# A change to a kernel

A Trainium2 kernel in raw Bass. Each change is traced through the code before it is run; then its result is given, and at the end why.

## The inputs

From the reference program:

~~~python
D_MODEL = 1024
BATCH = 1
SEQ = 256
DEPTH = 2
N_A = DEPTH // 2
N_B = DEPTH - N_A
N_META = 16
POOL_WINDOWS = (2, 4, 8, 16)
N_POOL_GROUPS = len(POOL_WINDOWS)
POOL_GROUP_DIM = D_MODEL // N_POOL_GROUPS
MAX_WINDOW = max(POOL_WINDOWS)
N_HEADS = 8
QK_NOPE_DIM = 128
QK_ROPE_DIM = 64
V_HEAD_DIM = 128
Q_LORA_RANK = 384
KV_LORA_RANK = 256
ROPE_THETA = 10000.0
ATTN_SCALE = (QK_NOPE_DIM + QK_ROPE_DIM) ** -0.5
Q_BLOCK = 128
N_EXPERT_GROUPS = 4
EXPERTS_PER_GROUP = 8
N_EXPERTS = N_EXPERT_GROUPS * EXPERTS_PER_GROUP
TOP_K_IN_GROUP = 2
D_EXPERT = 256
MOE_GROUP_ROWS = 256
RMS_EPS = 1e-6
NEG_INF = -1e30
D_FF = 2816
NORM_EPS = 1e-6
NSA_HEADS = 8
NSA_KV_HEADS = 2
NSA_GROUP = NSA_HEADS // NSA_KV_HEADS
NSA_HEAD_DIM = 64
CMP_BLOCK = 32
CMP_STRIDE = 16
SEL_BLOCK = 64
SEL_TOPK = 16
WINDOW = 512
FORCE_SCORE = 1e4
SSD_HEADS = 16
SSD_HEAD_DIM = 64
SSD_D_INNER = SSD_HEADS * SSD_HEAD_DIM
SSD_GROUPS = 2
SSD_STATE = 128
SSD_CONV = 4
SSD_CHUNK = 128
SSD_NORM_EPS = 1e-5
def setup_inputs(seed=0):
    out = dict(first_inputs(seed))
    for name, value in second_inputs(seed + 1).items():
        if name != "x":
            out[name + "_2"] = value
    return out
def setup_inputs(seed=0):
    import zlib
    import numpy as np
    out = dict(_drawn_inputs(seed))
    spreads = {}
    factors = {'b_q_norm': 3.362,
     'router_g_bias': 3.202,
     'a_cmp_pe_k_2': 191.128,
     'a_cmp_pe_v_2': 8.0,
     'c_w1_2': 8.0,
     'c_w2_2': 8.0,
     'c_ln_b_2': 5.739,
     'c_k_k_2': 7.438}
    for name, (base, spread) in spreads.items():
        noise = np.random.default_rng([zlib.crc32(name.encode()), seed]).standard_normal(out[name].shape)
        drawn = base * np.exp(spread * noise) if base else spread * noise
        out[name] = __import__('jax').numpy.asarray(drawn.astype(out[name].dtype))
    for name, factor in factors.items():
        out[name] = (out[name] * factor).astype(out[name].dtype)
    return out
~~~

## The kernel

This version passes the check below. Parts that the changes do not touch are left out, as marked.

~~~python
import math
from contextlib import ExitStack
import numpy as np
# ... lines 4 to 9 stand in the diff
P = 128
D = 1024
KT = D // P
SEQ = 256
N_META = 16
L1 = SEQ + N_META
Q_TILES_1 = [(0, 128), (128, 128), (256, 16)]
NEG = -1e30
EPS = [1e-6, 1e-5, 64e-5, 4e-6]
POOL_G = 4
POOL_WINDOWS = (2, 4, 8, 16)
HEADS = 8
NOPE = 128
ROPE = 64
# ... lines 24 to 27 left out
N_GROUPS = 4
PER_GROUP = 8
N_EXP = N_GROUPS * PER_GROUP
TURNS = N_EXP // 4
D_EXP = 256
CAP = 32
# ... lines 34 to 37 left out
HD = 64
CMP_BLOCK = 32
CMP_STRIDE = 16
N_CMP = (SEQ - CMP_BLOCK) // CMP_STRIDE + 1
SSD_HEADS = 16
SSD_GROUPS = 2
# ... lines 44 to 50 left out
RC = 32
# ... lines 52 to 57 left out
C_ID, C_ONE, C_CAUSAL, C_TRI, C_ROT, C_HEAD = 0, 128, 256, 384, 512, 640
C_COS, C_SIN = 768, 768 + L1
C_CMPM = C_SIN + L1
# ... lines 61 to 68 stand in the diff
def constants():
    c = np.zeros((P, C_END), np.float32)
# ... lines 71 to 88 left out
    tc = np.arange(RC)
    c[:, C_RWK:C_RWK + RC] = (p[:, None] % RC) < tc[None, :]
# ... lines 91 to 98 stand in the diff
def pool_counts():
    t = np.arange(L1)
# ... lines 101 to 103 left out
UNIT = 2048
# ... lines 105 to 136 left out
def pack_ffn(gate, up, down):
    g, u = (np.asarray(w).reshape(KT, P, FF_T, P).transpose(2, 1, 0, 3).reshape(FF_T, P, KT * P) for w in (gate, up))
    gu = np.concatenate([g, u], axis=2)
# ... lines 140 to 142 left out
def pack_experts(gate, up, down):
    g, u = (np.asarray(w).reshape(TURNS, 4, KT, P, D_EXP).transpose(0, 2, 3, 1, 4) for w in (gate, up))
# ... lines 145 to 154 stand in the diff
    first = [np.concatenate([i[f"a_cmp_w1_{kind}_2"][0].reshape(CMP_BLOCK, HD, HD).transpose(1, 0, 2).reshape(HD, -1)] * 2) for kind in "kv"]
    rows = [np.concatenate([i[f"a_cmp_pe_{kind}_2"][0].T] * 2) for kind in "kv"]
    second = [np.concatenate([i[f"a_cmp_w2_{kind}_2"][0]] * 2) for kind in "kv"]
    return np.concatenate([w.reshape(-1) for w in first]), np.concatenate(rows + second, axis=1).reshape(-1)
# ... lines 159 to 165 stand in the diff
    MOE_ORDER += _next[0:4] + [("dn", 4 * _i + n) for n in range(4)] + _next[4:]
def unit_order():
# ... lines 168 to 212 left out
    for layer in range(2):
# ... lines 214 to 237 left out
        self.sem = nc.alloc_semaphore(name)
# ... lines 239 to 242 left out
    def at(self, n):
        return self.sem, self.base + n
    def one(self):
        self.given += 1
        return self.sem, 1
# ... lines 248 to 257 left out
        self.units, at = [], {}
# ... lines 259 to 272 left out
        self.slot, self.before, self.turn = [], [], []
        used, turns = [s - SLOTS for s in range(SLOTS)], [0] * (SLOTS + EXTRA)
        for u, (name, _, _, _) in enumerate(self.units):
# ... lines 276 to 284 left out
    def take(self, name, i=0):
        assert self.units[self.taken][:2] == (name, i), (self.units[self.taken], name, i)
        self.taken += 1
        return self.taken - 1
# ... lines 289 to 292 left out
    def buf(self, u):
        _, _, rows, n = self.units[u]
        if self.slot[u] < SLOTS:
            return self.W[0:rows, self.slot[u], 0:n]
        return self.extra[0:rows, self.slot[u] - SLOTS, 0:n]
# ... lines 298 to 313 left out
        self.xn = nc.alloc_sbuf_tensor("xn", [P, KT, L1], F32)
        self.sq = nc.alloc_sbuf_tensor("sq", [P, KT, L1], F32)
        self.rs = nc.alloc_sbuf_tensor("rs", [P, 2, L1], F32)
        self.cst = nc.alloc_sbuf_tensor("cst", [P, C_END], F32)
        self.vec = nc.alloc_sbuf_tensor("vec", [P, VEC_ROWS], F32)
        self.stream = Stream(nc, ins)
        self.ps = nc.alloc_psum_tensor("ps", [P, 8, 512], F32)
        self.small = nc.alloc_sbuf_tensor("small", [P, 8], F32)
        self.eps = nc.alloc_sbuf_tensor("eps", [P, len(EPS)], F32)
        self.dve_step, self.act_step = Signal(nc, "dve_step"), Signal(nc, "act_step")
    def sig(self, name):
        if name not in self.signals:
            self.signals[name] = self.spare.pop() if self.spare else Signal(self.nc, name)
        return self.signals[name].begin()
# ... lines 328 to 333 left out
    def fullest(self, engine, count):
        return engine.value_load(count[0:1, 0:1], min_val=0, max_val=L1)
    def con(self, at, n=P):
        return self.cst[:, at:at + n]
    def col(self, name, i=0, n=1):
        at = VEC_AT[name] + i
        return self.vec[:, at:at + n]
# ... lines 341 to 343 left out
def rms_norm(K, src, dst, gain, eps=1e-6, add_to=None, factor=1.0):
# ... lines 345 to 347 left out
    squared_a, squared_v = K.sig("squared"), K.sig("squared_v")
    summed, rooted, scaled, inverse = K.sig("summed"), K.sig("rooted"), K.sig("scaled"), K.sig("inverse")
# ... lines 350 to 383 left out
        self.name, self.x, self.store, self.T, self.token_tiles, self.by, self.after, self.onto = name, x, store, T, tiles, by, after, onto
# ... lines 385 to 393 left out
        self.K, self.group = K, group
        self.loads = [(g, b) for g in group for b in range(len(g.loads))]
    def run(self, before={}, banks=8):
        K, nc, S = self.K, self.K.nc, self.K.stream
        made = K.sig("lin_made")
# ... lines 399 to 439 left out
            def take(eng, by):
                for n, (i, (at, cw, tile)) in enumerate(tiles):
                    g, b = self.loads[i]
                    if g.by != by:
                        continue
                    if g.onto is not None:
                        eng.wait_ge(*done[id(g.onto)])
                    eng.wait_ge(*made.at(n + 1))
                    c = g.loads[b][0]
                    if g.token_tiles:
                        last = g.store(tile, c, cw, K.ps[0:g.token_tiles[tile][1], n % banks, 0:cw])
                    else:
                        last = g.store((c + at) // P, K.ps[0:cw, n % banks, 0:g.T])
                    last.then_inc(*stored[by].one())
# ... lines 454 to 462 left out
    nc, I = K.nc, K.ins
# ... lines 464 to 476 left out
def pool_mixer(K):
    nc, I = K.nc, K.ins
    gt = KT // POOL_G
    with ExitStack() as ctx:
        pad = max(POOL_WINDOWS)
        run = ctx.enter_context(nc.sbuf_tensor("run", [P, 2, KT, pad + L1], F32))
        S = K.stream
# ... lines 484 to 487 left out
        made, stored = K.sig("tile_made"), K.sig("tile_stored")
# ... lines 489 to 517 left out
        def _(pe):
            pe.wait_ge(*S.arrived(w_unit))
            for g in range(POOL_G):
                pe.wait_ge(*pooled.at(g + 1))
                for m in range(gt):
# ... lines 523 to 525 left out
                    mm.then_inc(*made.one())
def first_of(dve, K, mask, score, top):
    nc, n = K.nc, mask.shape[2]
    iota = K.con(C_IOTA + 8 - n, n).rearrange("p (a n) -> p a n", a=1).to_broadcast([P, 3, n])
# ... lines 530 to 547 stand in the diff
            u = S.take(f"moe_{what}_{layer}", j)
            if what == "gu":
                gu[j] = u
                S.free(u, gu_done.at(j + 1))
# ... lines 552 to 559 stand in the diff
            S.advance(sp)
        @block.tensor
# ... lines 562 to 568 stand in the diff
        @block.scalar
# ... lines 570 to 651 stand in the diff
        do(v.reduce_max(S(8, 9), G, AX))
# ... lines 653 to 666 stand in the diff
        do(v.scalar_tensor_tensor(out=S(24, 32), in0=S(40, 48), scalar=NEG, in1=S(24, 32), op0=ALU.mult, op1=ALU.add))
        do(v.reduce_max(S(11, 12), S(24, 32), AX))
        v.tensor_tensor(S(56, 57), S(11, 12), S(10, 11), ALU.subtract).then_inc(*ex.one())
# ... lines 670 to 711 stand in the diff
    hidT = sb("slot_hidT", [P, 2, ET, P])
    yt = sb("slot_y", [P, 2, D])
    s = lambda name: Signal(nc, f"slot_{name}_{layer}")
    sel_made, gated_made, x_made, xg_a, xg_v = s("sel"), s("gated"), s("x_made"), s("xg_a"), s("xg_v")
# ... lines 716 to 725 stand in the diff
                    pe.wait_ge(xg_v.sem, i)
# ... lines 727 to 735 stand in the diff
            pe.wait_ge(xg_v.sem, min(i + 2, TURNS))
# ... lines 737 to 739 left out
        def gate_up(i, ks):
            for k in ks:
                pe.wait_ge(*S.arrived(gu[KT * i + k]))
# ... lines 743 to 747 left out
                mm.then_inc(gu_done.sem, 1)
        def turn_hidden(i):
            pe.wait_ge(hid_made.sem, i + 1)
            pe.wait_ge(xg_a.sem, min(i + 2, TURNS))
            for m in range(ET):
                mm = nc.tensor.transpose(K.ps[:, 2, m * P:(m + 1) * P], hid[:, i % 2, m * P:(m + 1) * P], K.con(C_ID))
# ... lines 754 to 762 stand in the diff
                    for j in range(4):
                        R = slice(j * CAP, (j + 1) * CAP)
# ... lines 765 to 780 stand in the diff
            gate_up(i, (0, 1))
# ... lines 782 to 796 left out
            if i:
# ... lines 798 to 842 stand in the diff
                v.tensor_tensor(hid[:, (i - 1) % 2], sil[:, (i - 1) % 2], K.ps[:, (i - 1) % 2, D_EXP:2 * D_EXP], ALU.mult).then_inc(hid_made.sem, 1)
                dve.wait_ge(hid_turned.sem, i)
                v.tensor_copy(hidT[:, (i - 1) % 2], K.ps[:, 2, 0:ET * P].rearrange("p (m c) -> p m c", m=ET)).then_inc(hidT_made.sem, 1)
# ... lines 846 to 865 stand in the diff
    silu_made, gated = sg("silu_made"), sg("gated")
    gate_up_ready = lambda i, j: (gu_made.sem, 3 * i + j + 1) if j < 3 else gu_done.at(KT * (i + 1))
# ... lines 868 to 873 stand in the diff
        pe.wait_ge(copied.sem, 1)
        def gate_up(i, j):
            e = 4 * i + j
            if e:
                pe.wait_ge(hid_made.sem, ET * e)
# ... lines 879 to 891 left out
        for n, (i, half, j, m) in enumerate(downs):
# ... lines 893 to 898 left out
            for k in range(ET):
# ... lines 900 to 903 left out
                if n % 16 == 15:
                    mm.then_inc(dn_done.sem, 1)
            if n % 16 < 15:
                mm.then_inc(d_made.sem, 1)
    def scalar(act):
        for e in range(N_EXP):
            act.wait_ge(*gate_up_ready(*divmod(e, 4)))
            for m in range(ET):
# ... lines 912 to 918 stand in the diff
            for m in range(ET):
                dve.wait_ge(silu_made.sem, ET * e + m + 1)
                nc.vector.tensor_tensor(sil[:, e % 2, m], sil[:, e % 2, m], K.ps[:, 7, 0:L1], ALU.mult).then_inc(gated.sem, 1)
                dve.wait_ge(gated.sem, ET * e + m + 1)
                nc.vector.tensor_tensor(hid[:, e % 4, m], sil[:, e % 2, m], K.ps[:, 2 + m, 0:L1], ALU.mult).then_inc(hid_made.sem, 1)
        for n, (i, half, j, m) in enumerate(downs):
# ... lines 925 to 953 left out
def mla_heads(K, oT):
    nc, S = K.nc, K.stream
# ... lines 956 to 961 left out
    with ExitStack() as ctx:
        def sb(name, shape):
            return ctx.enter_context(nc.sbuf_tensor(name, shape, F32))
# ... lines 965 to 968 left out
        turn, latr = sb("mla_turn", [P, L1]), sb("lat_root", [P, 2, L1])
# ... lines 970 to 972 left out
        rs = K.rs[:, 1]
# ... lines 974 to 976 left out
        hk_made, hq_made, sq_made, summed, rooted = K.sig("hk_made"), K.sig("hq_made"), K.sig("squared"), K.sig("summed"), K.sig("rooted")
# ... lines 978 to 981 left out
        s_made, s_ready, e_made, p_ready = K.sig("s_made"), K.sig("s_ready"), K.sig("e_made"), K.sig("p_ready")
# ... lines 983 to 1168 left out
        def _(dve):
# ... lines 1170 to 1213 left out
            for u in range(n + 3):
                if u < n:
# ... lines 1216 to 1218 left out
                    ps, to = K.ps[:, u % 2], Sc[:, u % 3]
# ... lines 1220 to 1252 left out
def final_norm(K):
    nc = K.nc
    rms_norm(K, K.h[:], K.xn[:], K.col("final_norm", 0, KT))
    with nc.Block() as block:
# ... lines 1257 to 1263 stand in the diff
        self.made, self.squared, self.inverse = K.sig("out_made"), K.sig("out_rooted"), K.sig("out_inverse")
        self.scaled_v, self.scaled_a, self.turned = K.sig("out_scaled_v"), K.sig("out_scaled_a"), K.sig("out_turned")
# ... lines 1266 to 1270 left out
    def tensor(self, pe):
        nc, K = self.K.nc, self.K
        for t in range(2):
            pe.wait_ge(*self.scaled_v.at(t + 1))
            pe.wait_ge(*self.scaled_a.at(t + 1))
            for k in range(KT):
                mm = nc.tensor.transpose(K.ps[:, k // 2, k % 2 * SEQ + t * P:k % 2 * SEQ + (t + 1) * P], self.y[:, t, k * P:(k + 1) * P], K.con(C_ID))
                if t == 1 and k % 2 == 1:
                    mm.then_inc(*self.turned.one())
    def scalar(self, act):
        nc, K = self.K.nc, self.K
        eps = EPS.index(self.grow * 1e-6)
        for t in range(2):
            act.wait_ge(*self.made.at(t + 1))
            link(act, K.act_step, nc.scalar.activation(self.junk[:, t].rearrange("p (b n) -> p b n", b=2), self.bank(t), ACT.Square, accum_out=self.ss[:, 0, t:t + 1]))
            nc.scalar.activation(self.ss[:, 1, t:t + 1], self.ss[:, 0, t:t + 1], ACT.Sqrt, bias=K.eps[:, eps:eps + 1],
                                 scale=self.grow / D).then_inc(*self.squared.one())
            act.wait_ge(*self.inverse.at(t + 1))
            nc.scalar.activation(self.y[:, t, 512:], self.bank(t)[:, 1], ACT.Copy, scale=self.ss[:, 2, t:t + 1]).then_inc(*self.scaled_a.one())
    def vector(self, dve):
        nc, K = self.K.nc, self.K
        for t in range(2):
            dve.wait_ge(*self.squared.at(t + 1))
            nc.vector.reciprocal(self.ss[:, 2, t:t + 1], self.ss[:, 1, t:t + 1]).then_inc(*self.inverse.one())
            dve.wait_ge(*self.inverse.at(t + 1))
            nc.vector.tensor_scalar(self.y[:, t, 0:512], self.bank(t)[:, 0], self.ss[:, 2, t:t + 1], None, ALU.mult).then_inc(*self.scaled_v.one())
        for k in range(KT):
            dve.wait_ge(*self.turned.at(k // 2 + 1))
            nc.vector.scalar_tensor_tensor(out=K.h[:, k, 0:SEQ], in0=K.ps[:, k // 2, k % 2 * SEQ:(k % 2 + 1) * SEQ], scalar=self.gain[:, k:k + 1],
                                           in1=K.h[:, k, 0:SEQ], op0=ALU.mult, op1=ALU.add)
def ffn(K, name, g_in, g_out):
    nc, S = K.nc, K.stream
# ... lines 1303 to 1305 left out
    with ExitStack() as ctx:
        def sb(label, shape, dt=F32):
            return ctx.enter_context(nc.sbuf_tensor(f"{label}_{K.next()}", shape, dt))
        high, low = sb("ffn_wh", [P, parts, UNIT], F32R), sb("ffn_wl", [P, parts, UNIT], F32R)
# ... lines 1310 to 1312 left out
        sil, hid = sb("ffn_sil", [P, 2, SEQ]), sb("ffn_hid", [P, 2, SEQ])
        sq = K.sq[:, :, 0:SEQ]
        rs = K.rs[:, 1, 0:SEQ]
        x_high, x_split, squared, summed = K.sig("x_high"), K.sig("x_split"), K.sig("squared"), K.sig("squares_added")
        totalled, rooted = K.sig("summed"), K.sig("rooted")
# ... lines 1318 to 1322 left out
        last = len(FF_ORDER) - 1
# ... lines 1324 to 1450 left out
def nsa_ssd(K, gain, post_gain):
    nc = K.nc
    X = K.xn[:, :, 0:SEQ]
    xk = lambda k: X[:, k]
    xt = lambda k, t0, tn: X[:, k, t0:t0 + tn]
    with ExitStack() as outer:
        joined = outer.enter_context(nc.sbuf_tensor("joined", [P, 2, 512 + SSD_INNER], F32))
        with ExitStack() as ctx:
            def sb(name, shape):
                return ctx.enter_context(nc.sbuf_tensor(name, shape, F32))
# ... lines 1461 to 1464 left out
            with ExitStack() as inner:
                qkv = inner.enter_context(nc.sbuf_tensor("qkv", [P, 8, SEQ], F32))
                xbc = inner.enter_context(nc.sbuf_tensor("xbc", [P, XBC // P, SEQ], F32))
# ... lines 1468 to 1473 left out
        def turn(m):
            for j in range(2):
                for t in range(2):
                    at = (2 * m + j) * P
                    mm = nc.tensor.transpose(K.ps[:, m % 4, (2 * j + t) * P:(2 * j + t + 1) * P], joined[:, t, at:at + P], K.con(C_ID))
            return mm
        project_joined(K, turn, lambda feat, m: feat[:, 2 * m:2 * m + 2], (512 + SSD_INNER) // P, "ab_out", post_gain)
def branches(K, X, qkv, tv, xbc, z, cv, rows, dta, acs, joined):
    nc, S = K.nc, K.stream
    scale = HD ** -0.5
# ... lines 1484 to 1488 left out
    half = CMP_STRIDE
# ... lines 1490 to 1496 left out
        def sb(name, shape):
            return ctx.enter_context(nc.sbuf_tensor(name, shape, F32))
# ... lines 1499 to 1508 left out
        misc, first = S.take("cmp_misc"), [S.take("cmp_w1", j) for j in range(2)]
# ... lines 1510 to 1519 left out
        gated, conv_done = K.sig("gated"), K.sig("pooled")
        s_made, s_ready, e_made = K.sig("s_made"), K.sig("s_ready"), K.sig("e_made")
# ... lines 1522 to 1798 left out
    nc, S = K.nc, K.stream
    with ExitStack() as ctx:
        feat = ctx.enter_context(nc.sbuf_tensor(f"feat_{K.next()}", [P, n, SEQ], F32))
        made, taken, unit_done = K.sig("tile_made"), K.sig("tile_stored"), K.sig("unit_done")
# ... lines 1803 to 1848 left out
        def sb(name, shape):
            return ctx.enter_context(nc.sbuf_tensor(name, shape, F32))
# ... lines 1851 to 1855 left out
        ms = sb("ssd_ms", [P, 2, SSD_GROUPS, 2])
        made, taken = K.sig("tile_made"), K.sig("tile_stored")
# ... lines 1858 to 1905 left out
        made, s_ready, e_made, ready = K.sig("s_made"), K.sig("s_ready"), K.sig("e_made"), K.sig("p_ready")
# ... lines 1907 to 1991 left out
        def sb(name, shape):
            return ctx.enter_context(nc.sbuf_tensor(name, shape, F32))
# ... lines 1994 to 2019 left out
        def turn(m):
            at = K.ps[:, m % 4].rearrange("p (a q s t) -> p a s q t", a=2, q=4, s=2)
            for s in range(2):
                for a in range(2):
                    mm = nc.tensor.transpose(at[:, a, s], y[:, 2 * m + s, a * P:(a + 1) * P], K.con(C_ID))
            return mm
# ... lines 2026 to 2030 left out
        def sb(name, shape):
            return ctx.enter_context(nc.sbuf_tensor(name, shape, F32))
# ... lines 2033 to 2054 left out
        def vector(dve):
            nc.vector.tensor_tensor(xx[:, :, 1:], X[:, :, 0:SEQ - 1], X[:, :, 1:], ALU.subtract)
            link(dve, K.dve_step, nc.vector.tensor_scalar(xx[:, :, 0:1], X[:, :, 0:1], -1.0, None, ALU.mult))
            for i in MIX_ORDER:
                for kt in range(KT):
                    last = nc.vector.scalar_tensor_tensor(out=mix[i][:, kt], in0=xx[:, kt], scalar=K.col("c_mu_2", 8 * i + kt),
                                                          in1=X[:, kt], op0=ALU.mult, op1=ALU.add)
                last.then_inc(*mix_made.one())
        project.run(before={"vector": vector})
def rwkv_factors(K, mix_v, v, r, k, sg, a, kk, ar, cl):
    nc, S = K.nc, K.stream
# ... lines 2066 to 2070 left out
        kk_in, squared, summed, rooted = K.sig("s_ready"), K.sig("squared"), K.sig("summed"), K.sig("rooted")
# ... lines 2072 to 2116 left out
            def take(c):
                return nc.scalar.copy(v[:, c], K.ps[:, 4 + c % 4, 0:QW])
# ... lines 2119 to 2179 left out
    made, masked = K.sig("tile_made"), K.sig("tile_stored")
# ... lines 2181 to 2243 left out
        made, taken = K.sig("tile_made"), K.sig("tile_stored")
# ... lines 2245 to 2297 left out
        S, Sd = (room2[:, j * KT * HD:(j + 1) * KT * HD].rearrange("p (f i) -> p f i", i=HD) for j in range(2))
# ... lines 2299 to 2377 left out
def rwkv_output(K, y, v, low, g, bon, tmp):
    nc, S = K.nc, K.stream
    n = 4 * N_RC
    with ExitStack() as ctx:
        def sb(name, shape):
            return ctx.enter_context(nc.sbuf_tensor(name, shape, F32))
        st = sb("rw_st", [P, 4, n, 1])
        sq_in, sq_done, scaled = K.sig("exp_asked"), K.sig("exp_done"), K.sig("gated")
        g_made, g_taken = K.sig("lin_made"), K.sig("lin_stored_s")
        unit = S.take("ln_rows")
# ... lines 2388 to 2451 left out
def second_block(K):
    for layer in range(2):
        gain = lambda j: K.col("norm_gains_2", (6 * layer + j) * KT, KT)
# ... lines 2455 to 2461 left out
    K = Core(nc, ins)
    load_all(K)
    first_block(K)
    second_block(K)
    store_tokens(K, out)
# ... lines 2467 to 2477 stand in the diff
       "w_gate", "w_up", "w_down", "final_norm", "norm_gains_2", "ffn1_w_gate_2", "ffn1_w_up_2", "ffn1_w_down_2",
# ... lines 2479 to 2493 left out
~~~

## The check

Each version is built for the chip and then run in the instruction-level simulator with its race detector on. The run must end, and the outputs must be finite and agree with the reference within bounds. A version can fail by a data race, a semaphore race, a deadlock, NaN or inf, wrong values, a read of memory that it has not written, or a refusal by the build. The simulator fills memory that was never written with NaN and refuses most reads of bytes that still belong to an earlier tile.

## Change 1, to the kernel above

~~~diff
--- before.py
+++ after.py
@@ -4,6 +4,7 @@
 import concourse.bass as bass
 from concourse import mybir
 F32 = mybir.dt.float32
+F32R = mybir.dt.float32r
 ALU = mybir.AluOpType
 ACT = mybir.ActivationFunctionType
 AX = mybir.AxisListType.X
@@ -61,8 +62,9 @@
 C_RWK = C_CMPM + 2 * (N_CMP + 1)
 C_IOTA = C_RWK + 2 * RC
 C_HSEL = C_IOTA + 8
-C_TRI1 = C_HSEL + 2
-C_SLOT = C_TRI1 + P
+C_TWO = C_HSEL + 2
+C_QUART = C_TWO + N_GROUPS + N_EXP
+C_SLOT = C_QUART + 1
 C_SINH = C_SLOT + CAP
 C_TAIL = C_SINH + L1
 C_END = C_TAIL + N_META
@@ -91,8 +93,9 @@
     c[:, C_RWK + RC:C_RWK + 2 * RC] = (p[:, None] % RC) <= tc[None, :]
     c[:, C_IOTA:C_IOTA + 8] = 8.0 - np.arange(8)
     c[:, C_HSEL:C_HSEL + 2] = (p[:, None] // 64) == np.arange(2)[None, :]
-    c[:, C_TRI1:C_TRI1 + P] = p[:, None] < p[None, :]
-    c[:, C_SLOT:C_SLOT + CAP] = np.arange(CAP)
+    c[:, C_TWO:C_QUART] = p[:, None] % 64 == np.arange(N_GROUPS + N_EXP)[None, :]
+    c[:, C_QUART] = p % 32 == 0
+    c[:, C_SLOT:C_SLOT + CAP] = 1 + np.arange(CAP)
     c[:, C_SINH:C_SINH + L1] = np.where(p[:, None] % 64 < 32, -1.0, 1.0) * c[:, C_SIN:C_SIN + L1]
     c[:, C_TAIL:C_TAIL + N_META] = np.where(np.arange(N_META)[None, :] <= p[:, None] % 32 - 16, 0.0, NEG)
     return c
@@ -145,10 +148,11 @@
     gu = np.concatenate([g, u], axis=4)
     dn = np.asarray(down).reshape(TURNS, 4, D_EXP // P, P, 2, 512).transpose(0, 4, 2, 3, 1, 5)
     return np.ascontiguousarray(gu).reshape(-1), np.ascontiguousarray(dn).reshape(-1)
-ROUTER = KT * (N_GROUPS + N_EXP) + N_GROUPS + N_EXP
+ROUTER = KT * 64 + N_GROUPS + N_EXP
 CMP_MISC = 2 * CMP_BLOCK + 2 * HD
 def pack_router(i, layer):
-    w = np.concatenate([i["router_g"][layer], i["router_e"][layer]], axis=1).reshape(KT, P, -1).transpose(1, 0, 2).reshape(P, -1)
+    w = np.concatenate([i["router_g"][layer], i["router_e"][layer]], axis=1)
+    w = np.pad(w, ((0, 0), (0, 64 - w.shape[1]))).reshape(KT, P, -1).transpose(1, 0, 2).reshape(P, -1)
     b = np.concatenate([i["router_g_bias"][layer], i["router_e_bias"][layer]])
     return np.concatenate([w, np.broadcast_to(b[None], (P, len(b)))], axis=1).reshape(-1)
 def pack_compress(i):
@@ -159,7 +163,7 @@
 FF_ORDER = [("gu", b) for b in range(4)]
 for _u in range(FF_T // 2):
     FF_ORDER += [("dn", _u)] + [("gu", b) for b in (2 * _u + 4, 2 * _u + 5) if b < FF_T]
-EXTRA = 4
+EXTRA = 6
 MOE_ORDER = [("gu", k) for k in range(KT)]
 for _i in range(TURNS):
     _next = [("gu", KT * (_i + 1) + k) for k in range(KT) if _i + 1 < TURNS]
@@ -530,18 +534,19 @@
     link(dve, K.dve_step, nc.vector.tensor_tensor(score, mask, iota, ALU.mult))
     link(dve, K.dve_step, nc.vector.reduce_max(top, score, AX))
     link(dve, K.dve_step, nc.vector.tensor_tensor(mask, score, top.to_broadcast([P, 3, n]), ALU.is_equal))
-def moe(K, layer):
+def moe(K, layer, gain):
     nc, S = K.nc, K.stream
     with ExitStack() as ctx:
         def sb(name, shape, dt=F32):
             return ctx.enter_context(nc.sbuf_tensor(f"{name}_{layer}", shape, dt))
         gate, pos = sb("gate", [P, 3, N_EXP]), sb("pos", [P, 3, N_EXP])
         count = sb("count", [1, 1], mybir.dt.int32)
-        xt = sb("xt", [P, 3, D])
+        xh, xl, xr = sb("xh", [P, 2, D], F32R), sb("xl", [P, 2, D], F32R), sb("xr", [N_META, D])
+        small = sb("small", [P, 3, 64])
         S.extra = sb("w_extra", [P, EXTRA, UNIT])
         counted, placed, priced = K.sig("counted"), K.sig("pos_ready"), K.sig("gates_ready")
-        x_taken = K.sig("x_taken")
-        routing = route(K, layer, ctx, gate, pos, count, xt, counted, placed, priced, x_taken)
+        x_taken, xl_made = K.sig("x_taken"), K.sig("xl_made")
+        routing = route(K, layer, ctx, gain, small, gate, pos, count, (xh, xl, xr), counted, placed, priced, x_taken, xl_made)
         gu_done, dn_done = K.sig("experts_gu_done"), K.sig("experts_dn_done")
         gu, dn = {}, {}
         for what, j in MOE_ORDER:
@@ -552,8 +557,8 @@
             else:
                 dn[j] = u
                 S.free(u, dn_done.at(j + 1))
-        over_all = experts_over_all(K, layer, ctx, gate, priced, gu, dn, gu_done, dn_done)
-        in_slots = experts_in_slots(K, layer, ctx, gate, pos, xt, placed, x_taken, gu, dn, gu_done, dn_done)
+        in_slots = experts_in_slots(K, layer, ctx, gate, pos, (xh, xl, xr), placed, x_taken, xl_made, gu, dn, gu_done, dn_done)
+        over_all = experts_over_all(K, layer, ctx, small, in_slots["room"], in_slots["first_taken"], gate, priced, gu, dn, gu_done, dn_done)
         block = ctx.enter_context(nc.Block())
         @block.sync
         def _(sp):
@@ -562,7 +567,9 @@
         def _(pe):
             routing["tensor"](pe)
             pe.wait_ge(*counted.at(1))
-            with pe.If(K.fullest(pe, count) > CAP):
+            fullest = K.fullest(pe, count)
+            in_slots["tensor_first"](pe)
+            with pe.If(fullest > CAP):
                 over_all["tensor"](pe)
             with pe.Else():
                 in_slots["tensor"](pe)
@@ -570,82 +577,131 @@
         def _(act):
             routing["scalar"](act)
             act.wait_ge(*counted.at(1))
-            with act.If(K.fullest(act, count) > CAP):
+            fullest = K.fullest(act, count)
+            in_slots["scalar_first"](act)
+            with act.If(fullest > CAP):
                 over_all["scalar"](act)
             with act.Else():
                 in_slots["scalar"](act)
         @block.vector
         def _(dve):
-            routing["vector"](dve)
+            routing["vector"](dve, in_slots["vector_first"])
             dve.wait_ge(*counted.at(1))
-            with dve.If(K.fullest(dve, count) > CAP):
+            fullest = K.fullest(dve, count)
+            in_slots["vector_second"](dve)
+            with dve.If(fullest > CAP):
                 over_all["vector"](dve)
             with dve.Else():
                 in_slots["vector"](dve)
         gu_done.given += KT * TURNS
         dn_done.given += 4 * TURNS
         S.extra = None
-def route(K, layer, ctx, gate, pos, count, xt, counted, placed, priced, x_taken):
+def route(K, layer, ctx, gain, small, gate, pos, count, x, counted, placed, priced, x_taken, xl_made):
     nc, S_ = K.nc, K.stream
     nr = N_GROUPS + N_EXP
+    xh, xl, xr = x
     def sb(name, shape):
         return ctx.enter_context(nc.sbuf_tensor(f"{name}_{layer}", shape, F32))
     unit = S_.take(f"router_{layer}")
-    wr = S_.buf(unit)[:, 0:KT * nr].rearrange("p (k n) -> p k n", n=nr)
-    bias = S_.buf(unit)[:, KT * nr:]
+    wr = S_.buf(unit)[:, 0:KT * 64].rearrange("p (k n) -> p k n", n=64)
+    bias = S_.buf(unit)[:, KT * 64:]
     lg = sb("lg", [P, 3, nr])
-    small = sb("small", [P, 3, 64])
     mask = sb("mask", [P, 3, N_EXP])
     logits, biased = K.sig("logits"), K.sig("biased")
+    scaled, squared, summed, rooted = K.sig("scaled"), K.sig("squared"), K.sig("summed"), K.sig("rooted")
+    sums_out, logits_out, by_tokens, inverse = K.sig("squared_v"), K.sig("made"), K.sig("s_made"), K.sig("inverse")
     ex, exd = K.sig("exp_asked"), K.sig("exp_done")
     x_turned, chosen, found = K.sig("t_made"), K.sig("chosen"), K.sig("placed")
     S_.free(unit, biased.at(1))
+    sums, lgT = K.rs[:, 0], K.rs[:, 1]
+    AT = 288
     def tensor(pe):
         pe.wait_ge(*S_.arrived(unit))
-        for i, (t0, tn) in enumerate(Q_TILES_1):
-            for k in range(KT):
-                mm = nc.tensor.matmul(K.ps[0:tn, 6, i * nr:(i + 1) * nr], K.xn[:, k, t0:t0 + tn], wr[:, k], start=k == 0, stop=k == KT - 1)
+        for k in range(KT):
+            pe.wait_ge(*scaled.at(k + 1))
+            g = 64 * (k % 2)
+            mm = nc.tensor.matmul(K.ps[g:g + 64, 6, 0:L1], wr[:, k], K.xn[:, k], start=k < 2, stop=k >= KT - 2, tile_position=(0, g))
         mm.then_inc(*logits.one())
-        for n in range(6):
-            i, half = divmod(n, 2)
+        for k in range(KT):
+            pe.wait_ge(*squared.at(k + 1))
+            g = 32 * (k % 4)
+            mm = nc.tensor.matmul(K.ps[g:g + 32, 7, 0:L1], K.con(C_ONE, 32), K.sq[:, k], start=k < 4, stop=k >= KT - 4, tile_position=(0, g))
+        mm.then_inc(*summed.one())
+        def turn(n):
+            half, i = divmod(n, 3)
             t0, tn = Q_TILES_1[i]
             for k in range(4):
                 mm = nc.tensor.transpose(K.ps[0:tn, n, k * P:(k + 1) * P], K.xn[:, 4 * half + k, t0:t0 + tn], K.con(C_ID))
             mm.then_inc(*x_turned.one())
+        turn(0)
+        pe.wait_ge(*sums_out.at(1))
+        for i, (t0, tn) in enumerate(Q_TILES_1):
+            mm = nc.tensor.matmul(K.ps[0:tn, 7, AT + i:AT + i + 1], sums[:, t0:t0 + tn], K.con(C_QUART, 1), start=True, stop=True)
+        mm.then_inc(*by_tokens.one())
+        pe.wait_ge(*logits_out.at(1))
+        for i, (t0, tn) in enumerate(Q_TILES_1):
+            mm = nc.tensor.matmul(K.ps[0:tn, 6, AT + i * nr:AT + (i + 1) * nr], lgT[:, t0:t0 + tn], K.con(C_TWO, nr), start=True, stop=True)
+        mm.then_inc(*by_tokens.one())
+        for n in range(1, 6):
+            turn(n)
         pe.wait_ge(*chosen.at(1))
         for j, (t0, kn_) in enumerate(Q_TILES_1):
             mm = nc.tensor.matmul(K.ps[0:1, 7, 3 * N_EXP:4 * N_EXP], K.cst[0:kn_, C_ONE:C_ONE + 1], mask[0:kn_, j], start=j == 0, stop=j == 2)
-        for i, (t0, tn) in enumerate(Q_TILES_1):
+        for i in range(3):
             for j in range(i + 1):
                 kn_ = Q_TILES_1[j][1]
-                before = K.cst[0:kn_, C_TRI1:C_TRI1 + tn] if j == i else K.cst[0:kn_, C_ONE:C_ONE + tn]
-                mm = nc.tensor.matmul(K.ps[0:tn, 7, i * N_EXP:(i + 1) * N_EXP], before, mask[0:kn_, j], start=j == 0, stop=j == i)
+                before = K.cst[0:kn_, C_TRI:C_TRI + P] if j == i else K.cst[0:kn_, C_ONE:C_ONE + P]
+                mm = nc.tensor.matmul(K.ps[:, 7, i * N_EXP:(i + 1) * N_EXP], before, mask[0:kn_, j], start=j == 0, stop=j == i)
         mm.then_inc(*found.one())
     def scalar(act):
         def take(n):
-            i, half = divmod(n, 2)
+            half, i = divmod(n, 3)
             tn = Q_TILES_1[i][1]
+            to = (xh[:, i] if i < 2 else xr[:])[:, half * 512:(half + 1) * 512]
             act.wait_ge(*x_turned.at(n + 1))
-            return nc.scalar.copy(xt[0:tn, i, half * 512:(half + 1) * 512], K.ps[0:tn, n])
-        take(0)
+            return nc.scalar.activation(to, K.ps[0:tn, n], ACT.Copy, scale=small[0:tn, i, 21:22])
+        for k in range(KT):
+            nc.scalar.activation(K.sq[:, k], K.h[:, k], ACT.Square).then_inc(*squared.one())
+        act.wait_ge(*summed.at(1))
+        nc.scalar.copy(sums, K.ps[:, 7, 0:L1]).then_inc(*sums_out.one())
+        act.wait_ge(*by_tokens.at(1))
+        eps = EPS.index(1e-6)
+        nc.scalar.activation(small[:, 0:2, 20:21].rearrange("p i a -> p (i a)"), K.ps[:, 7, AT:AT + 2], ACT.Sqrt, bias=K.eps[:, eps:eps + 1], scale=1.0 / D)
+        nc.scalar.activation(small[0:N_META, 2, 20:21], K.ps[0:N_META, 7, AT + 2:AT + 3], ACT.Sqrt, bias=K.eps[0:N_META, eps:eps + 1],
+                             scale=1.0 / D).then_inc(*rooted.one())
+        act.wait_ge(*inverse.at(1))
+        for n in range(3):
+            last = take(n)
+        last.then_inc(*x_taken.one())
         act.wait_ge(*ex.at(1))
         nc.scalar.activation(small[:, :, 4:8], small[:, :, 0:4], ACT.Exp).then_inc(*exd.one())
-        for n in range(1, 5):
-            take(n)
+        for n in range(3, 6):
+            last = take(n)
+        last.then_inc(*x_taken.one())
         act.wait_ge(*ex.at(2))
         nc.scalar.activation(small[:, :, 57:58], small[:, :, 56:57], ACT.Exp).then_inc(*exd.one())
-        take(5).then_inc(*x_taken.one())
-    def vector(dve):
+    def vector(dve, build_first):
         def do(ins):
             link(dve, K.dve_step, ins)
         v = nc.vector
         S = lambda a, b: small[:, :, a:b]
-        v.memset(mask[:], 0.0)
+        groups = lambda ap: ap.rearrange("p t (g e) -> p t g e", g=N_GROUPS)
+        of_group = S(12, 16).rearrange("p t (g e) -> p t g e", e=1).to_broadcast([P, 3, N_GROUPS, PER_GROUP])
+        in_group = lambda a: S(a, a + PER_GROUP).rearrange("p t (g e) -> p t g e", g=1).to_broadcast([P, 3, N_GROUPS, PER_GROUP])
+        for k in range(KT):
+            v.tensor_scalar(K.xn[:, k], K.h[:, k], gain[:, k:k + 1], None, ALU.mult).then_inc(*scaled.one())
+        v.memset(small[:], 1.0)
         do(v.memset(lg[:], 0.0))
+        dve.wait_ge(*logits.at(1))
+        v.tensor_copy(lgT, K.ps[:, 6, 0:L1]).then_inc(*logits_out.one())
+        dve.wait_ge(*rooted.at(1))
+        v.reciprocal(S(21, 22), S(20, 21)).then_inc(*inverse.one())
+        dve.wait_ge(*inverse.at(1))
         dve.wait_ge(*S_.arrived(unit))
-        dve.wait_ge(*logits.at(1))
+        dve.wait_ge(*by_tokens.at(2))
         for i, (t0, tn) in enumerate(Q_TILES_1):
-            last = v.tensor_tensor(lg[0:tn, i], K.ps[0:tn, 6, i * nr:(i + 1) * nr], bias[0:tn], ALU.add)
+            last = v.scalar_tensor_tensor(out=lg[0:tn, i], in0=K.ps[0:tn, 6, AT + i * nr:AT + (i + 1) * nr], scalar=small[0:tn, i, 21:22], in1=bias[0:tn],
+                                          op0=ALU.mult, op1=ALU.add)
         last.then_inc(*biased.one())
         dve.wait_ge(*biased.now())
         G = lg[:, :, 0:N_GROUPS]
@@ -653,14 +709,8 @@
         v.tensor_tensor(S(0, 4), G, S(8, 9).to_broadcast([P, 3, 4]), ALU.subtract).then_inc(*ex.one())
         do(v.tensor_tensor(S(12, 16), G, S(8, 9).to_broadcast([P, 3, 4]), ALU.is_equal))
         first_of(dve, K, S(12, 16), S(16, 20), S(9, 10))
-        for g in range(N_GROUPS):
-            E = lg[:, :, N_GROUPS + g * PER_GROUP:N_GROUPS + (g + 1) * PER_GROUP]
-            m = S(12 + g, 13 + g).to_broadcast([P, 3, PER_GROUP])
-            if g == 0:
-                do(v.tensor_tensor(S(24, 32), E, m, ALU.mult))
-            else:
-                do(v.tensor_tensor(S(32, 40), E, m, ALU.mult))
-                do(v.tensor_tensor(S(24, 32), S(24, 32), S(32, 40), ALU.add))
+        do(v.tensor_tensor(groups(mask[:]), groups(lg[:, :, N_GROUPS:nr]), of_group, ALU.mult))
+        do(v.reduce_sum(S(24, 32), mask[:].rearrange("p t (g e) -> p t e g", g=N_GROUPS), AX))
         do(v.reduce_max(S(10, 11), S(24, 32), AX))
         do(v.tensor_tensor(S(40, 48), S(24, 32), S(10, 11).to_broadcast([P, 3, 8]), ALU.is_equal))
         first_of(dve, K, S(40, 48), S(32, 40), S(9, 10))
@@ -670,42 +720,42 @@
         do(v.tensor_tensor(S(48, 56), S(24, 32), S(11, 12).to_broadcast([P, 3, 8]), ALU.is_equal))
         first_of(dve, K, S(48, 56), S(32, 40), S(9, 10))
         do(v.tensor_tensor(S(24, 32), S(40, 48), S(48, 56), ALU.add))
-        for g in range(N_GROUPS):
-            for i, (t0, tn) in enumerate(Q_TILES_1):
-                last = v.tensor_tensor(mask[0:tn, i, g * PER_GROUP:(g + 1) * PER_GROUP], small[0:tn, i, 24:32],
-                                       small[0:tn, i, 12 + g:13 + g].to_broadcast([tn, PER_GROUP]), ALU.mult)
-        last.then_inc(*chosen.one())
+        v.tensor_tensor(groups(mask[:]), in_group(24), of_group, ALU.mult).then_inc(*chosen.one())
+        def low(half):
+            at = slice(half * 512, (half + 1) * 512)
+            for i in range(2):
+                last = v.scalar_tensor_tensor(out=xl[:, i, at], in0=K.ps[:, 3 * half + i], scalar=small[:, i, 21:22], in1=xh[:, i, at],
+                                              op0=ALU.mult, op1=ALU.subtract)
+            last.then_inc(*xl_made.one())
+        dve.wait_ge(*x_taken.at(1))
+        low(0)
+        dve.wait_ge(*found.at(1))
+        do(v.reduce_max(small[0:1, 0, 63:64], K.ps[0:1, 7, 3 * N_EXP:4 * N_EXP], AX))
+        v.tensor_copy(count[:], small[0:1, 0, 63:64]).then_inc(*counted.one())
+        v.tensor_tensor(pos[:], K.ps[:, 7, 0:3 * N_EXP].rearrange("p (t e) -> p t e", t=3), mask[:], ALU.mult).then_inc(*placed.one())
+        dve.wait_ge(*placed.at(1))
+        build_first(dve, 0)
+        dve.wait_ge(*x_taken.at(2))
+        low(1)
         dve.wait_ge(*exd.at(2))
         do(v.reduce_sum(S(58, 59), S(4, 8), AX))
         do(v.tensor_scalar(S(59, 60), S(57, 58), 1.0, None, ALU.add))
         do(v.tensor_tensor(S(60, 61), S(58, 59), S(59, 60), ALU.mult))
         do(v.reciprocal(S(61, 62), S(60, 61)))
-        dve.wait_ge(*found.at(1))
-        do(v.reduce_max(small[0:1, 0, 63:64], K.ps[0:1, 7, 3 * N_EXP:4 * N_EXP], AX))
-        v.tensor_copy(count[:], small[0:1, 0, 63:64]).then_inc(*counted.one())
-        for i, (t0, tn) in enumerate(Q_TILES_1):
-            last = v.scalar_tensor_tensor(out=pos[0:tn, i], in0=K.ps[0:tn, 7, i * N_EXP:(i + 1) * N_EXP], scalar=1.0, in1=mask[0:tn, i],
-                                          op0=ALU.add, op1=ALU.mult)
-        do(last)
-        for i, (t0, tn) in enumerate(Q_TILES_1):
-            last = v.tensor_scalar(pos[0:tn, i], pos[0:tn, i], -1.0, None, ALU.add)
-        last.then_inc(*placed.one())
         do(v.tensor_tensor(S(62, 63), S(61, 62), S(57, 58), ALU.mult))
         do(v.tensor_tensor(S(32, 40), S(40, 48), S(61, 62).to_broadcast([P, 3, 8]), ALU.mult))
         do(v.tensor_tensor(S(24, 32), S(48, 56), S(62, 63).to_broadcast([P, 3, 8]), ALU.mult))
         do(v.tensor_tensor(S(32, 40), S(32, 40), S(24, 32), ALU.add))
-        for g in range(N_GROUPS):
-            last = v.tensor_tensor(gate[:, :, g * PER_GROUP:(g + 1) * PER_GROUP], S(32, 40),
-                                   S(12 + g, 13 + g).to_broadcast([P, 3, PER_GROUP]), ALU.mult)
-        last.then_inc(*priced.one())
+        v.tensor_tensor(groups(gate[:]), in_group(32), of_group, ALU.mult).then_inc(*priced.one())
         dve.wait_ge(*priced.now())
     return {"tensor": tensor, "scalar": scalar, "vector": vector}
-def experts_in_slots(K, layer, ctx, gate, pos, xt, placed, x_taken, gu, dn, gu_done, dn_done):
+def experts_in_slots(K, layer, ctx, gate, pos, x, placed, x_taken, xl_made, gu, dn, gu_done, dn_done):
     nc, S = K.nc, K.stream
     ET = D_EXP // P
-    def sb(name, shape):
-        return ctx.enter_context(nc.sbuf_tensor(f"{name}_{layer}", shape, F32))
-    sel, gated = sb("sel", [P, 2, 3, P]), sb("sel_gated", [P, 2, 3, P])
+    xh, xl, xr = x
+    def sb(name, shape, dt=F32):
+        return ctx.enter_context(nc.sbuf_tensor(f"{name}_{layer}", shape, dt))
+    sel, selr, gated = sb("sel", [P, 2, 2, P], F32R), sb("sel_rest", [N_META, 2, P]), sb("sel_gated", [P, 2, 3, P])
     xg = sb("xg", [P, 2, KT, P])
     spread = sb("spread", [P, 2, L1])
     sil, hid = sb("slot_sil", [P, 2, D_EXP]), sb("slot_hid", [P, 2, D_EXP])
@@ -716,10 +766,13 @@
     spread_made, spread_taken = s("spread"), s("spread_out")
     silu_made, hid_made, hid_turned, hidT_made = s("silu"), s("hid"), s("turn"), s("hidT")
     y_taken, back, added = s("y_out"), s("back"), s("added")
-    def tensor(pe):
+    def tensor(pe, first=False):
         def gather(i, halves):
             pe.wait_ge(sel_made.sem, i + 1)
             for half in halves:
+                if i == 0:
+                    pe.wait_ge(*x_taken.at(half + 1))
+                    pe.wait_ge(*xl_made.at(half + 1))
                 if half == 0 and i >= 2:
                     pe.wait_ge(hidT_made.sem, i - 1)
                 if half == 1 and i >= 1:
@@ -727,9 +780,11 @@
                 if half == 1 and i >= 2:
                     pe.wait_ge(spread_taken.sem, i - 1)
                 for k in range(4):
-                    for t, (t0, tn) in enumerate(Q_TILES_1):
-                        f = (4 * half + k) * P
-                        mm = nc.tensor.matmul(K.ps[:, 2 + half, k * P:(k + 1) * P], xt[0:tn, t, f:f + P], sel[0:tn, i % 2, t], start=t == 0, stop=t == 2)
+                    f, to = (4 * half + k) * P, K.ps[:, 2 + half, k * P:(k + 1) * P]
+                    for t in range(2):
+                        nc.tensor.matmul(to, xh[:, t, f:f + P], sel[:, i % 2, t], start=t == 0, stop=False)
+                        nc.tensor.matmul(to, xl[:, t, f:f + P], sel[:, i % 2, t], start=False, stop=False)
+                    mm = nc.tensor.matmul(to, xr[:, f:f + P], selr[:, i % 2], start=False, stop=True)
                 mm.then_inc(x_made.sem, 1)
         def turn_gates(i):
             pe.wait_ge(gated_made.sem, i + 1)
@@ -754,9 +809,9 @@
             mm.then_inc(hid_turned.sem, 1)
         def down(i):
             pe.wait_ge(hidT_made.sem, i + 1)
-            if i:
-                pe.wait_ge(y_taken.sem, i)
             for half in range(2):
+                if i:
+                    pe.wait_ge(y_taken.sem, 2 * i - 1 + half)
                 for k in range(ET):
                     u = dn[4 * i + 2 * half + k]
                     pe.wait_ge(*S.arrived(u))
@@ -765,16 +820,19 @@
                         mm = nc.tensor.matmul(K.ps[R, 4 + half, :], hidT[:, i % 2, k, R], S.buf(u)[:, j * 512:(j + 1) * 512],
                                               start=k == 0, stop=k == ET - 1, tile_position=(0, j * CAP))
                     mm.then_inc(dn_done.sem, 1)
+                if half == 0 and i == TURNS - 1:
+                    by_token(i, range(0, 4))
         def by_token(i, ms):
-            pe.wait_ge(y_taken.sem, i + 1)
+            pe.wait_ge(y_taken.sem, 2 * i + 1 + ms[0] // 4)
             pe.wait_ge(spread_taken.sem, i + 1)
             for m in ms:
                 if KT * i + m >= 2:
                     pe.wait_ge(added.sem, KT * i + m - 1)
                 nc.tensor.matmul(K.ps[:, 6 + m % 2, 0:L1], yt[:, i % 2, m * P:(m + 1) * P], spread[:, i % 2],
                                  start=True, stop=True).then_inc(back.sem, 1)
-        pe.wait_ge(*x_taken.at(1))
-        gather(0, (0, 1))
+        if first:
+            gather(0, (0, 1))
+            return
         for i in range(TURNS):
             pe.wait_ge(xg_a.sem, i + 1)
             pe.wait_ge(xg_v.sem, i + 1)
@@ -798,45 +856,56 @@
                 by_token(i - 1, range(4, KT))
         turn_hidden(TURNS - 1)
         down(TURNS - 1)
-        by_token(TURNS - 1, range(KT))
-    def scalar(act):
+        by_token(TURNS - 1, range(4, KT))
+    def scalar(act, first=False):
         def take_x(i):
             act.wait_ge(x_made.sem, 2 * i + 1)
             nc.scalar.copy(xg[:, i % 2, 0:4], K.ps[:, 2].rearrange("p (k s) -> p k s", k=4)).then_inc(xg_a.sem, 1)
-        take_x(0)
+        if first:
+            take_x(0)
+            return
         for i in range(TURNS + 1):
             if i:
                 act.wait_ge(*gu_done.at(KT * i))
                 nc.scalar.activation(sil[:, (i - 1) % 2], K.ps[:, (i - 1) % 2, 0:D_EXP], ACT.Silu).then_inc(silu_made.sem, 1)
-                act.wait_ge(*dn_done.at(4 * i))
-                nc.scalar.copy(yt[:, (i - 1) % 2].rearrange("p (a n) -> p a n", a=2), K.ps[:, 4:6, :]).then_inc(y_taken.sem, 1)
+                for half in range(2):
+                    act.wait_ge(*dn_done.at(4 * i - 2 + 2 * half))
+                    nc.scalar.copy(yt[:, (i - 1) % 2, half * 512:(half + 1) * 512], K.ps[:, 4 + half]).then_inc(y_taken.sem, 1)
             if i + 1 < TURNS:
                 take_x(i + 1)
             if i < TURNS:
                 act.wait_ge(spread_made.sem, i + 1)
                 nc.scalar.copy(spread[:, i % 2], K.ps[:, 3, 0:L1]).then_inc(spread_taken.sem, 1)
-    def vector(dve):
+    def vector(dve, first=0):
         v = nc.vector
         slots = lambda ap: ap.rearrange("p (e c) -> p e c", c=CAP)
         column = lambda ap, tn: ap.rearrange("p (e a) -> p e a", a=1).to_broadcast([tn, 4, CAP])
-        def build(i):
+        def choose(i):
             if i >= 2:
                 dve.wait_ge(spread_made.sem, i - 1)
             for t, (t0, tn) in enumerate(Q_TILES_1):
                 iota = K.cst[0:tn, C_SLOT:C_SLOT + CAP].rearrange("p (a c) -> p a c", a=1).to_broadcast([tn, 4, CAP])
-                last = v.tensor_tensor(slots(sel[0:tn, i % 2, t]), iota, column(pos[0:tn, t, 4 * i:4 * i + 4], tn), ALU.is_equal)
+                to = sel[:, i % 2, t] if t < 2 else selr[:, i % 2]
+                last = v.tensor_tensor(slots(to), iota, column(pos[0:tn, t, 4 * i:4 * i + 4], tn), ALU.is_equal)
             last.then_inc(sel_made.sem, 1)
+        def price(i):
             dve.wait_ge(sel_made.sem, i + 1)
             for t, (t0, tn) in enumerate(Q_TILES_1):
-                last = v.tensor_tensor(slots(gated[0:tn, i % 2, t]), slots(sel[0:tn, i % 2, t]), column(gate[0:tn, t, 4 * i:4 * i + 4], tn), ALU.mult)
+                chosen = sel[:, i % 2, t] if t < 2 else selr[:, i % 2]
+                last = v.tensor_tensor(slots(gated[0:tn, i % 2, t]), slots(chosen), column(gate[0:tn, t, 4 * i:4 * i + 4], tn), ALU.mult)
             last.then_inc(gated_made.sem, 1)
         def take_x(i):
             dve.wait_ge(x_made.sem, 2 * i + 2)
             v.tensor_copy(xg[:, i % 2, 4:8], K.ps[:, 3].rearrange("p (k s) -> p k s", k=4)).then_inc(xg_v.sem, 1)
-        dve.wait_ge(*placed.at(1))
-        build(0)
-        build(1)
-        take_x(0)
+        if first == 1:
+            choose(0)
+            return
+        if first == 2:
+            take_x(0)
+            return
+        price(0)
+        choose(1)
+        price(1)
         for i in range(TURNS + 1):
             if i:
                 dve.wait_ge(silu_made.sem, i)
@@ -846,20 +915,23 @@
             if i + 1 < TURNS:
                 take_x(i + 1)
             if i + 2 < TURNS:
-                build(i + 2)
+                choose(i + 2)
+                price(i + 2)
             if i:
                 for m in range(KT):
                     dve.wait_ge(back.sem, KT * (i - 1) + m + 1)
                     v.tensor_tensor(K.h[:, m], K.h[:, m], K.ps[:, 6 + m % 2, 0:L1], ALU.add).then_inc(added.sem, 1)
-    return {"tensor": tensor, "scalar": scalar, "vector": vector}
-def experts_over_all(K, layer, ctx, gate, priced, gu, dn, gu_done, dn_done):
+    return {"tensor": tensor, "scalar": scalar, "vector": vector, "tensor_first": lambda pe: tensor(pe, True),
+            "scalar_first": lambda act: scalar(act, True), "vector_first": lambda dve, i: vector(dve, 1),
+            "vector_second": lambda dve: vector(dve, 2), "room": yt, "first_taken": (xg_a, xg_v)}
+def experts_over_all(K, layer, ctx, small, room, first_taken, gate, priced, gu, dn, gu_done, dn_done):
     nc, S = K.nc, K.stream
     ET = D_EXP // P
     def sb(name, shape):
         return ctx.enter_context(nc.sbuf_tensor(f"{name}_{layer}", shape, F32))
     gT = sb("gT", [N_EXP, L1])
-    sil = sb("sil", [P, 2, ET, L1])
-    hid = sb("hid", [P, 4, ET, L1])
+    sil = room[:].rearrange("p a d -> p (a d)")[:, 0:2 * ET * L1].rearrange("p (b m t) -> p b m t", b=2, m=ET)
+    hid = K.sq[:].rearrange("p (j m) t -> p j m t", m=ET)
     sg = lambda name: Signal(nc, f"all_{name}_{layer}")
     turned, copied, gate_spread = sg("turned"), sg("copied"), sg("gate_spread")
     gu_made, hid_made, d_made, d_taken = sg("gu_made"), sg("hid_made"), sg("d_made"), sg("d_taken")
@@ -868,6 +940,10 @@
     downs = [(i, half, j, m) for i in range(TURNS) for half in range(2) for j in range(4) for m in range(4)]
     def tensor(pe):
         pe.wait_ge(*priced.at(1))
+        for taken in first_taken:
+            pe.wait_ge(taken.sem, 1)
+        for i, (t0, tn) in enumerate(Q_TILES_1):
+            nc.tensor.matmul(K.ps[:, 6, t0:t0 + tn], small[0:tn, i, 21:22].to_broadcast([tn, P]), K.cst[0:tn, C_ID:C_ID + tn], start=True, stop=True)
         for i, (t0, tn) in enumerate(Q_TILES_1):
             mm = nc.tensor.transpose(K.ps[0:N_EXP, 7, t0:t0 + tn], gate[0:tn, i], K.cst[0:tn, C_ID:C_ID + tn])
         mm.then_inc(turned.sem, 1)
@@ -912,7 +988,10 @@
                 nc.scalar.activation(sil[:, e % 2, m], K.ps[:, m, 0:L1], ACT.Silu).then_inc(silu_made.sem, 1)
     def vector(dve):
         dve.wait_ge(turned.sem, 1)
-        nc.vector.tensor_copy(gT[:], K.ps[0:N_EXP, 7, 0:L1]).then_inc(copied.sem, 1)
+        nc.vector.tensor_copy(gT[:], K.ps[0:N_EXP, 7, 0:L1])
+        for k in range(KT):
+            last = nc.vector.tensor_tensor(K.xn[:, k], K.xn[:, k], K.ps[:, 6, 0:L1], ALU.mult)
+        last.then_inc(copied.sem, 1)
         def hidden(e):
             dve.wait_ge(gate_spread.sem, e + 1)
             dve.wait_ge(*gate_up_ready(*divmod(e, 4)))
@@ -1257,7 +1336,6 @@
         @block.vector
         def _(dve):
             nc.vector.tensor_copy(K.h[:, :, 0:SEQ], K.xn[:, :, N_META:])
-F32R = mybir.dt.float32r
 class PostNorm:
     def __init__(self, K, gain, factor):
         self.K, self.gain, self.grow = K, gain, factor ** -2
@@ -2467,11 +2545,9 @@
 def first_block(K):
     rms_norm(K, K.h[:], K.xn[:], K.col("a_norm", 0, KT))
     pool_mixer(K)
-    rms_norm(K, K.h[:], K.xn[:], K.col("ffn_norm", 0, KT))
-    moe(K, 0)
+    moe(K, 0, K.col("ffn_norm", 0, KT))
     mla(K)
-    rms_norm(K, K.h[:], K.xn[:], K.col("ffn_norm", KT, KT))
-    moe(K, 1)
+    moe(K, 1, K.col("ffn_norm", KT, KT))
     final_norm(K)
 INS = ["x", "meta_tokens", "a_norm", "a_w", "a_scale", "b_norm", "b_w_dq", "b_q_norm", "b_w_uq", "b_w_o", "kv_norm",
        "w_dkv", "kv_lat_norm", "w_uk", "w_uv", "ffn_norm", "router_g", "router_g_bias", "router_e", "router_e_bias",
~~~

### Trace

1. Hunks in order.
- `F32R` moves up. Constants: `C_TRI1` goes, `C_TWO` (36 columns) and `C_QUART` (1) arrive, `C_SLOT` becomes 1..32.
- The router weight is padded to 64 columns per k; `EXTRA` goes 4 to 6.
- `moe` takes `gain`, splits `xt` into `xh`, `xl`, `xr`, allocates `small` itself, and runs the first gather before the branch.
- `route`: RMS norm folded in. DVE writes `xn`, memsets `small` and `lg`; ACT writes `sq`, `sums` and `small` 20; PE uses banks 6, 7 and 0..5.
- `first_of` users: group selection through 4-D views; `pos` becomes inclusive count times mask.
- `experts_in_slots`: `sel` in F32R plus `selr`, `y_taken` counted per half, last `by_token` split.
- `experts_over_all`: `sil` in `yt`, `hid` in `K.sq`, `xn` scaled through bank 6.
- `first_block` drops both `rms_norm` calls before `moe`.

2. Constants. `C_TWO` spans N_GROUPS + N_EXP = 36 columns and `p % 64 == n` sums the two 64-row halves of `lgT`. `C_QUART` takes rows 0, 32, 64, 96, one of each replicated group in `sums`. The router unit holds 512 + 36 = 548 columns, and `bias` starts at 512. These agree.

3. Are the packed groups safe in PSUM? Logits: k=0 starts rows 0..63, k=1 rows 64..127, and k=6, 7 stop. Squares: k=0..3 each start their own quadrant of bank 7. The Trainium skill's PSUM page states that zero regions are per bank and quadrant, so these starts do not clear each other. The token columns at 288 end at 396 in bank 6 and 291 in bank 7. PE enters them only after `logits_out` and `sums_out`, so the readers have left.

4. Who writes `small` before its reads, and in what order? DVE issues eight `tensor_scalar(...).then_inc(*scaled.one())`, then `v.memset(small[:], 1.0)` with no increment, then `do(v.memset(lg[:], 0.0))`, whose `dve_step` link makes only DVE wait. The memset covers all 192 columns, column 20 of each tile included.

5. ACT writes column 20: `nc.scalar.activation(small[:, 0:2, 20:21]..., ACT.Sqrt ...)` after `act.wait_ge(*by_tokens.at(1))`. Does that wait imply the memset is done? PE gives the first `by_tokens` after `pe.wait_ge(*sums_out.at(1))`. Earlier PE waits are the unit arrival, `scaled.at(1..8)` and `squared.at(1..8)`. `sums_out` comes from ACT itself after `summed`. The latest DVE event in this chain is scaled = 8, which precedes the memset.

6. Is there another edge from DVE? `logits_out`, the first DVE increment after the memset that anybody else waits on, is waited by PE only after the first `by_tokens.one()`. ACT waits `inverse` only after both Sqrt instructions. The DVE's `rooted` wait follows the memset in its queue, but constrains only the later reciprocal. So the memset and ACT's column-20 writes overlap in bytes, are both writes, and have no order. If the memset came late, the roots would be replaced by 1. On usual timing the memset finishes long before, so values would be right while the pair stays unordered.

7. Same place, rows 16..127 of tile 2: `reciprocal(S(21,22), S(20,21))` reads memset 1.0 there, so no NaN. Column 21 is written by DVE before `inverse`, which ACT waits before `take`.

8. Turned tiles. `turn(n)` uses half, i = divmod(n, 3), bank n; ACT takes 0..2, gives `x_taken` 1, then 3..5, `x_taken` 2. `low(0)` reads banks 0, 1 after 1; `low(1)` reads 3, 4 after 2. Bank sharing between ACT and DVE is ordered. Gather 0 writes bank 2 after `x_taken` 1 and bank 3 after `x_taken` 2 and `xl_made` 2. Closed.

9. Counts. Row 0 columns 96..127 of bank 7 complete before the i groups start; ACT's read of 288..290 precedes `chosen` through `rooted`. `pos` is at least 1 for chosen tokens and 0 otherwise, matching slots 1..32. That needs `C_TRI` to be inclusive and k before m; its lines are left out. `pos` is read full height, and the matmuls now write all 128 rows.

10. Deadlock in the last turn? `down(7)` half 0 brings `dn_done` to 30; ACT waits `dn_done.at(30)` and gives `y_taken` 15; `by_token(7, 0..3)` waits 2*7+1+0 = 15. m=3 waits `added` 58, which DVE reaches after adds m=0, 1 of turn 7. Half 1 then gives 32 and `y_taken` 16. Middle turn 3: half 0 waits `y_taken` 5, half 1 waits 6, the copies of turn 2. No cycle.

11. Overflow branch. `first_taken` waits and `priced` precede the bank 6 and 7 writes; `xn` is scaled before `copied`. `yt` and `sq` are idle by then. SBUF grows by 16 KiB of `w_extra` and 8 KiB of x copies, less about 13 KiB of `sil` and `hid`; the total cannot be formed.

12. Weighing. Step 6 is an unordered write pair present on every run, in both `moe` calls, and met early in the first one. Space and `C_TRI` are only unprinted possibilities. The forecast is that the race detector reports DVE's memset of `small` against ACT's Sqrt output.

Verdict before the run: it fails with a data race (chance of passing: 22 in 100).

### Result

The version failed with a data race.

~~~text
RaceCondition: Single-core race (core 0)
WRITE(small_0) without proper synchronization with prior op WRITE(small_0) which is DVE instruction #45, but this WRITE is only synchronized with DVE instructions through #44.
Prior Instruction I-4496 : DVE Memset out=[dt.float32@small_0_set:[[192, 128], [1, 192]]] mode=Const constant=1065353216 
Current Instruction I-4277 : ACT Activation wait:S[s_made]>=1 out=[dt.float32@small_0_set+20:[[192, 128], [64, 2]]] in=[dt.float32@ps_set+3872:[[4096, 128], [1, 2]], dt.float32@eps_set:[[4, 128], [1, 1]], 0.0009765625, 0] func=ActivationFunctionType.Sqrt 
Prior Instruction Traceback:
  File
~~~

## Trying a fix

Steps 4 to 6 found it: prior DVE #45 is the memset of all 192 columns of `small_0`; current I-4277 is ACT's first Sqrt into column 20. Its `s_made` chain covers DVE only through #44, the eighth `scaled`. The memset can be put before those increments.

~~~diff
--- before.py
+++ after.py
@@ -689,7 +689,7 @@
         of_group = S(12, 16).rearrange("p t (g e) -> p t g e", e=1).to_broadcast([P, 3, N_GROUPS, PER_GROUP])
         in_group = lambda a: S(a, a + PER_GROUP).rearrange("p t (g e) -> p t g e", g=1).to_broadcast([P, 3, N_GROUPS, PER_GROUP])
+        do(v.memset(small[:], 1.0))
         for k in range(KT):
             v.tensor_scalar(K.xn[:, k], K.h[:, k], gain[:, k:k + 1], None, ALU.mult).then_inc(*scaled.one())
-        v.memset(small[:], 1.0)
         do(v.memset(lg[:], 0.0))
         dve.wait_ge(*logits.at(1))
~~~

DVE now finishes the memset before the first `scaled` increment, so PE's `scaled` waits and its `s_made` increment carry that order to both Sqrt writes. Rows 16 to 127 of tile 2 keep their 1.0 for the reciprocal. No cross-engine count or space changes, and the build already fitted. What remains is a fault later in the run that this race hid: slot numbering through the unprinted `C_TRI`, the split gather's values, or the overflow branch. Chance of passing: 82 in 100.

The patched version passed the check.

The run confirms the order cure: the patched version passed the check, and it was not run on a chip. The patch cures the fault. It keeps the memset but makes DVE wait for it before scaling. The need for the `do` is not proven. An increment on the memset, awaited by ACT before the first Sqrt, is another place to mend, which was not run.

## Why change 1 failed

The rule comes from the message: a wait on a DVE increment covers DVE only through the instruction that carries it, so a later write stays unordered. The Trainium skill's architecture page also calls unsynchronised concurrent access to the same memory a real hazard. Before the change, `small` had no memset and ACT wrote no roots there. A late memset on a chip would replace the roots by 1.

The trace in hindsight. The forecast was right. Steps 4 to 6 decided it, and the message confirms them. One clause of step 9 is inexact and does not bear on the fault: `pos` is written full height from PSUM, but `choose` reads it over `0:tn` rows. Step 9 rested on `C_TRI` being inclusive and step 11 on a space total that cannot be formed, both on left-out lines. The patched version keeps those lines, so its pass settles for this check that the space fits and the values hold. No second fault was named. The same pair in the second `moe` call was not reported, since the failing run stopped at `small_0`; the patch mends both calls.

To carry over. When a change adds a write, such as a memset, of bytes that another engine is to read or write afterwards, trace that engine's waits back, through any engine in between, to the last increment they cover from the first writer. Check that this increment is carried by the write itself, or by a later compute instruction or a drain of that writer.
